# A change to a kernel

A Trainium2 kernel in Tile for eight cores. Each change is traced through the code before it is run; then its result is given, and at the end why.

## The inputs

From the reference program:

~~~python
D_MODEL = 2048
BATCH = 1
SEQ = 256
DEPTH = 1
GDN_HEADS = 8
GDN_DK = D_MODEL // 16
GDN_DV = D_MODEL // GDN_HEADS
GDN_QK = GDN_HEADS * GDN_DK
GDN_V = GDN_HEADS * GDN_DV
CONV_WIDTH = 4
RET_HEADS = 8
RET_DK = D_MODEL // 16
RET_DV = D_MODEL // RET_HEADS
RET_QK = RET_HEADS * RET_DK
RET_V = RET_HEADS * RET_DV
ROPE_BASE = 10000.0
CHUNK = 64
D_FF = ((8 * D_MODEL // 3 + 255) // 256) * 256
EPS = 1e-6
IN_SPLITS = (2 * GDN_QK + GDN_V, GDN_V, GDN_HEADS, GDN_HEADS,
             RET_QK, RET_QK, RET_V, RET_V, D_MODEL, D_MODEL)
N_IN = sum(IN_SPLITS)
kernel_name = "hybrid_gdn_retention_gated_merge"
_drawn_inputs = setup_float32
def setup_float32(seed: int = 0) -> dict:
    key = jax.random.key(0)
    ks = jax.random.split(key, 16)
    f32 = jnp.float32
    x = jax.random.normal(ks[0], (BATCH, SEQ, D_MODEL), f32)
    norm1_w = 1.0 + 0.02 * jax.random.normal(ks[1], (DEPTH, D_MODEL), f32)
    w_in = jax.random.normal(ks[2], (DEPTH, D_MODEL, N_IN), f32) * D_MODEL ** -0.5
    conv_w = jax.random.normal(ks[3], (DEPTH, CONV_WIDTH, 2 * GDN_QK + GDN_V), f32) * CONV_WIDTH ** -0.5
    a_log = jnp.log(jax.random.uniform(ks[4], (DEPTH, GDN_HEADS), f32, 1.0, 16.0))
    dt = jnp.exp(jax.random.uniform(ks[5], (DEPTH, GDN_HEADS), f32, float(np.log(1e-3)), float(np.log(1e-1))))
    dt_bias = dt + jnp.log(-jnp.expm1(-dt))
    gdn_norm_w = 1.0 + 0.02 * jax.random.normal(ks[6], (DEPTH, GDN_DV), f32)
    ret_norm_w = 1.0 + 0.02 * jax.random.normal(ks[7], (DEPTH, RET_V), f32)
    w_out = jax.random.normal(ks[8], (DEPTH, D_MODEL, D_MODEL), f32) * D_MODEL ** -0.5
    norm2_w = 1.0 + 0.02 * jax.random.normal(ks[9], (DEPTH, D_MODEL), f32)
    w_gate = jax.random.normal(ks[10], (DEPTH, D_MODEL, D_FF), f32) * D_MODEL ** -0.5
    w_up = jax.random.normal(ks[11], (DEPTH, D_MODEL, D_FF), f32) * D_MODEL ** -0.5
    w_down = jax.random.normal(ks[12], (DEPTH, D_FF, D_MODEL), f32) * D_FF ** -0.5
    norm_f_w = 1.0 + 0.02 * jax.random.normal(ks[13], (D_MODEL,), f32)
    return {"x": x, "norm1_w": norm1_w, "w_in": w_in, "conv_w": conv_w, "a_log": a_log,
            "dt_bias": dt_bias, "gdn_norm_w": gdn_norm_w, "ret_norm_w": ret_norm_w,
            "w_out": w_out, "norm2_w": norm2_w, "w_gate": w_gate, "w_up": w_up,
            "w_down": w_down, "norm_f_w": norm_f_w}
def setup_float32(seed=0):
    import zlib
    import numpy as np
    out = dict(_drawn_inputs(seed))
    spreads = {}
    factors = {'norm1_w': 3.097,
     'gdn_norm_w': 26.863,
     'ret_norm_w': 26.787,
     'norm2_w': 12.971,
     'norm_f_w': 7.703}
    for name, (base, spread) in spreads.items():
        noise = np.random.default_rng([zlib.crc32(name.encode()), seed]).standard_normal(out[name].shape)
        drawn = base * np.exp(spread * noise) if base else spread * noise
        out[name] = __import__('jax').numpy.asarray(drawn.astype(out[name].dtype))
    for name, factor in factors.items():
        out[name] = (out[name] * factor).astype(out[name].dtype)
    return out
def setup_inputs():
    return {k: jnp.asarray(v).astype(jnp.bfloat16) for k, v in setup_float32(0).items()}
~~~

## The kernel

This version passes the check below. Parts that the changes do not touch are left out, as marked.

~~~python
import heapq
from collections import deque
import numpy as np
import ml_dtypes
import concourse.bass as bass
import concourse.tile as tile
from concourse import mybir
BF = mybir.dt.bfloat16
F32 = mybir.dt.float32
A = mybir.AluOpType
AF = mybir.ActivationFunctionType
PE = mybir.EngineType.PE
# ... lines 13 to 15 left out
D = 2048
# ... lines 17 to 28 left out
def _const_tables():
    i = np.arange(128)[:, None]
    j = np.arange(128)[None, :]
    ident = (i == j).astype(np.float32)
    perm = np.zeros((128, 128), np.float32)
# ... lines 34 to 36 left out
    lev = np.zeros((128, 128), np.float32)
# ... lines 38 to 41 left out
    small = np.concatenate([lev, lev.T, perm], 1)
    inv = 10000.0 ** (-np.arange(0, 128, 2, dtype=np.float64) / 128)
    ang = np.arange(256, dtype=np.float64)[:, None] * inv[None, :]
    cos = np.concatenate([np.cos(ang), np.cos(ang)], 1).T
    sin = np.concatenate([np.sin(ang), np.sin(ang)], 1).T
    pos = np.arange(256, dtype=np.float64)[None, :]
    heads = []
    for h in range(8):
# ... lines 50 to 56 stand in the diff
class Pacer:
    def __init__(self):
        self.t = 0.0
        self.jobs = deque()
        self.due = []
        self.n = 0
    def at(self, delay, fn):
        self.n += 1
        heapq.heappush(self.due, (self.t + delay, self.n, fn))
# ... lines 66 to 68 left out
    def add(self, *jobs):
        self.jobs.extend(jobs)
    def step(self):
# ... lines 72 to 80 left out
    def fill(self, ns):
        end = self.t + ns
        while self.t < end and self.step():
            pass
    def until(self, cond):
        while not cond():
            if not self.step():
                if cond() or not self.due:
                    break
                t, _, fn = heapq.heappop(self.due)
                self.t = max(self.t, t)
                fn()
def kernel(tc: tile.TileContext, ins: dict, outs: list) -> None:
# ... lines 94 to 98 left out
    x = ins["x"]
    w_in = ins["w_in"]
    out = outs[0]
    V, S_, P_, T = nc.vector, nc.scalar, nc.gpsimd, nc.tensor
    pace = Pacer()
    with (
        tc.sbuf_pool(name="keep", bufs=1) as kp,
        tc.sbuf_pool(name="wpool", bufs=1) as wp,
        tc.sbuf_pool(name="work", bufs=1) as wk,
        tc.sbuf_pool(name="rot", bufs=2) as rt,
        tc.psum_pool(name="pd", bufs=3) as pd,
        tc.psum_pool(name="pg", bufs=1) as pg,
        tc.psum_pool(name="pm", bufs=3) as pm,
        tc.manual_schedule(engines={PE}),
    ):
# ... lines 114 to 116 left out
        with tc.collective(
            replica_groups=[list(range(8))], shared_outs=[s[:] for s in shared], sems=4
        ) as cc:
            def gather(idx, dst, src, cc=cc, ns=3000):
                inc = cc.remote_dma_broadcast_einops(
# ... lines 122 to 132 stand in the diff
                    nc.sync.dma_start(
                        xt[t][:, hf * 1024 : (hf + 1) * 1024],
                        x[0, t * 128 : (t + 1) * 128, hf * 1024 : (hf + 1) * 1024],
                    )
            stream = []
            def bulk(dst, src, flight=4):
                d = nc.sync.dma_start(dst, src)
                if len(stream) >= flight:
                    tc.add_manual_dep(
                        d.ins,
                        stream[-flight].ins.name,
                        mybir.DependencyInfo(
                            mybir.DependencyClass.Sync, mybir.DependencyReason.DATA
                        ),
                        reason="bulk in flight",
# ... lines 148 to 155 stand in the diff
            P_.dma_start(alog_b[:, 0:1], ins["a_log"][0:1, bass.ds(pid, 1)].to_broadcast([128, 1]))
            rows2 = wk.tile([4, 512], BF, name="rows2")
            for d0, c0, m in ((0, 1024, 128), (128, 0, 128), (256, 2048, 256)):
# ... lines 159 to 173 stand in the diff
            load_in(wc, 256, 2048, 256)
# ... lines 175 to 181 stand in the diff
            load_in(wt, 512, 12304, 256)
            load_in(wt, 768, 10256, 256)
            load_in(wt, 1024, 14352, 256)
            wo = wk.tile([128, 16, 256], BF, name="wo")
            for k0 in (0, 8):
                bulk(
                    wo[:, k0 : k0 + 8, :],
                    ins["w_out"][0, k0 * 128 : (k0 + 8) * 128, :].rearrange("(k p) c -> p k c", p=128),
                )
# ... lines 191 to 197 stand in the diff
            P_.memset(neghalf, -0.5)
            P_.memset(cst[:, 2:3], 1.0)
            ones = wk.tile([128, 1], BF, name="ones")
            P_.memset(ones[:], 1.0)
            identf = wk.tile([128, 128], F32, name="identf")
            P_.tensor_copy(identf[:], ident)
            S_.preload_act_table_set("natural_log_exp_and_others")
            rk_i = [None]
            def rsqrt(out_, in_, n):
                rk_i[0] = P_.tensor_tensor(out_, in_, cst[:, 0:n], A.pow)
            rows_ps = pm.tile([128, 16], BF, name="pmt")
            T.transpose(rows_ps[:], rows1[0:16, :], ident[0:16, 0:16])
            cols1 = wk.tile([128, 16], F32, name="cols1")
            V.tensor_copy(cols1[:], rows_ps[:])
            uT = wp.tile([128, 16, 256], BF, name="uT", offset=118784)
            st = wk.tile([128, 12], F32, name="st")
            ms, rs1, hr1 = st[:, 4:6], st[:, 6:8], st[:, 8:10]
            for hf in range(2):
                for t in range(2):
                    half = xt[t][:, hf * 1024 : (hf + 1) * 1024]
                    tp = pm.tile([128, 8, 128], BF, name="pmt")
                    for kk in range(8):
                        T.transpose(tp[:, kk, :], half[:, kk * 128 : (kk + 1) * 128], ident)
                    sq = wp.tile(
                        [128, 1024], BF, name=f"sq{hf}{t}", offset=65536 + 2048 * (2 * hf + t)
                    )
                    acc = st[:, 2 * hf + t : 2 * hf + t + 1]
                    if hf + t == 0:
                        V.scalar_tensor_tensor(sq[:], half, 1.0, half, A.mult, A.mult, accum_out=acc)
                    else:
                        S_.activation(sq[:], half, AF.Square, accum_out=acc)
                    if hf + t == 2:
                        V.tensor_tensor(ms, st[:, 0:2], st[:, 2:4], A.add)
                        V.tensor_scalar(ms, ms, 1.0 / D, EPS, A.mult, A.add)
# ... lines 232 to 240 left out
                    for kk in range(nv, 8):
                        k = hf * 8 + kk
                        S_.activation(
                            uT[:, k, t * 128 : (t + 1) * 128],
                            tp[:, kk, :],
                            AF.Copy,
                            scale=cols1[:, k : k + 1],
                        )
            def job_c(c0s, evacs):
                pss = [pd.tile([128, 256], F32, name="dps") for _ in c0s]
                for h8 in range(2):
                    for c0, ps in zip(c0s, pss):
                        for k in range(h8 * 8, h8 * 8 + 8):
                            T.matmul(
                                ps[:], wc[:, k, c0 : c0 + 128], uT[:, k, :], start=(k == 0), stop=(k == 15)
                            )
                            yield 131
                for ps, ev in zip(pss, evacs):
                    ev(ps)
            def job_t(t, c0, ev):
                ps = pd.tile([128, 256], F32, name="dps")
                for k in range(16):
                    T.matmul(
                        ps[:],
                        uT[:, k, t * 128 : (t + 1) * 128],
                        wt[:, k, c0 : c0 + 256],
# ... lines 267 to 270 left out
                ev(ps)
# ... lines 272 to 277 left out
            def conv_silu(ps, r0, dst, after, eng=V):
                pp = rt.tile([128, 256], F32, name="pp")
                V.tensor_tensor(pp[:], ps[:], rrow[:], A.mult)
                acc = rt.tile([128, 256], F32, name="cacc")
                eng.tensor_scalar(acc[:], pp[:], cols[:, r0 + 3 : r0 + 4], None, A.mult)
                for j in range(1, 4):
                    eng.scalar_tensor_tensor(
                        acc[:, j:256],
                        pp[:, 0 : 256 - j],
                        cols[:, r0 + 3 - j : r0 + 4 - j],
                        acc[:, j:256],
                        A.mult,
                        A.add,
                    )
                with tc.issue_after(last[after].ins):
                    return S_.activation(dst, acc[:], AF.Silu)
            def ev_k(ps):
# ... lines 295 to 304 left out
                for i in range(4):
                    T.transpose(
                        cv_ps[:, 4 * i : 4 * i + 4], rows2[:, i * 128 : (i + 1) * 128], ident[0:4, 0:4]
# ... lines 308 to 310 left out
                last["silu_k"] = conv_silu(ps, 0, ksT[:], "ln")
            def ev_q(ps):
                conv_silu(ps, 4, qsT[:], "exp")
            def ev_v(j):
                return lambda ps: conv_silu(ps, 8 + 4 * j, vsT[:, j, :], "exp")
            pace.add(job_c([0], [ev_k]))
            pace.fill(8 * 131)
            ab_ps = pm.tile([128, 2, 16], F32, name="pmt")
            for t in range(2):
                for k in range(16):
                    T.matmul(
                        ab_ps[:, t, :],
                        uT[:, k, t * 128 : (t + 1) * 128],
                        wab[:, k, :],
# ... lines 325 to 340 left out
            V.tensor_scalar(xa, ab[:, :, 1], alog[:, 1:2], None, A.add)
            V.scalar_tensor_tensor(sp, xa, -1.0, xa, A.mult, A.min)
            S_.activation(sp, sp, AF.Exp)
            S_.activation(ea, alog[:, 0:1], AF.Exp)
            S_.activation(beta, ab[:, :, 0], AF.Exp, scale=-1.0)
            V.tensor_scalar(sp, sp, 1.0, None, A.add)
            ln_i = S_.activation(sp, sp, AF.Ln)
            last["ln"] = ln_i
            with tc.issue_after(ln_i.ins):
                S_.preload_act_table_set("silu_and_others")
            V.scalar_tensor_tensor(sp, xa, 0.0, sp, A.max, A.add)
            V.tensor_scalar(g, sp, ea, -1.0, A.mult, A.mult)
            V.tensor_scalar(beta, beta, 1.0, None, A.add)
            V.reciprocal(beta, beta)
# ... lines 355 to 360 stand in the diff
                    V.tensor_tensor(raw[:], ps[:], rrow[:], A.mult)
                    t1 = rt.tile([128, 256], BF, name="rt1", bufs=1)
                    P_.tensor_tensor(t1[:], raw[:], rotab[:, 512 * s : 512 * s + 256], A.mult)
                    def g_():
                        pr = pm.tile([128, 256], F32, name="pmt")
                        T.matmul(pr[:], perm, raw[:], start=True, stop=True)
                        t2 = rt.tile([128, 256], BF, name="rt2", bufs=1)
                        V.tensor_tensor(t2[:], pr[:], rotab[:, 512 * s + 256 : 512 * s + 512], A.mult)
                        V.tensor_tensor(rot[s][:], t1[:], t2[:], A.add)
                        ready.add(s)
                        if len(ready) == 2:
                            pace.at(1300, scores)
                    pace.at(800, g_)
                return f
            def scores():
# ... lines 376 to 382 left out
                ready.add("sc")
                for fn in waiting:
                    pace.at(1800, fn)
            waiting = []
            rv = [wk.tile([128, 256], BF, name=f"rv{t}") for t in range(2)]
            pb = [wk.tile([128, 256], BF, name=f"pb{t}") for t in range(2)]
            def ev_rv(t):
                def f(ps):
                    S_.activation(rv[t][:], ps[:], AF.Copy, scale=st[:, 6 + t : 7 + t])
                    if "sc" in ready:
                        pace.at(1500, lambda: ob(t))
                    else:
                        waiting.append(lambda: ob(t))
                return f
            def ob(t):
# ... lines 398 to 403 left out
                bst = rt.tile([128, 6], F32, name="bst")
                V.bn_stats(bst[:], ob_ps[:])
                mv = rt.tile([128, 4], F32, name="mv")
                V.bn_aggr(mv[:, 0:2], bst[:])
                V.tensor_scalar(mv[:, 2:3], mv[:, 1:2], EPS, None, A.add)
                rsqrt(mv[:, 3:4], mv[:, 2:3], 1)
# ... lines 410 to 415 stand in the diff
                def f(ps):
                    if i % 2 == 0:
                        S_.activation(gt[t][i][:], ps[:], AF.Silu, scale=st[:, 6 + t : 7 + t])
                    else:
                        S_.activation(gt[t][i][:], ps[:], AF.Tanh, scale=st[:, 8 + t : 9 + t])
# ... lines 421 to 433 stand in the diff
                                T.transpose(
                                    mx_ps[:, j * 128 : (j + 1) * 128], mx[:, j * 128 : (j + 1) * 128], ident
                                )
                            mxT = wk.tile([128, 256], BF, name=f"mxT{t}")
# ... lines 438 to 444 stand in the diff
            cols2 = wk.tile([128, 2], F32, name="cols2")
            xoT = wk.tile([128, 2, 256], BF, name="xoT")
            def out_proj(t):
                ps = pd.tile([128, 2, 128], F32, name="dps")
                for j in range(2):
                    for k in range(16):
                        T.matmul(
                            ps[:, j, :],
# ... lines 453 to 457 left out
                pace.t += 2100
                V.tensor_tensor(h1[t][:], ps[:], xoT[:, :, t * 128 : (t + 1) * 128], A.add)
                sq = rt.tile([128, 2, 128], BF, name="hsq")
                S_.activation(sq[:], h1[t][:], AF.Square)
                hpay = wk.tile([128, 257], BF, name=f"hpay{t}")
                for j in range(2):
                    V.tensor_scalar(
                        hpay[:, j * 128 : (j + 1) * 128], h1[t][:, j, :], cols2[:, j : j + 1], None, A.mult
                    )
                def send():
# ... lines 468 to 471 left out
                    gather(2 + t, hall[t], hpay[:])
                    ready.add(("hall", t))
                pace.at(900, send)
            def rstd2(t):
                r2 = rt.tile([128, 4], F32, name="r2")
                V.reduce_sum(r2[:, 0:1], hall[t][:, :, 256:257], axis=mybir.AxisListType.XY)
                V.tensor_scalar(r2[:, 1:2], r2[:, 0:1], 1.0 / D, EPS, A.mult, A.add)
# ... lines 479 to 484 left out
            pace.until(lambda: not pace.jobs)
            pace.add(
# ... lines 487 to 504 left out
            P_.tensor_scalar(muif[:], levT, -1.0, None, A.is_ge)
            P_.tensor_scalar(mui, levT, -1.0, None, A.is_ge)
            P_.tensor_scalar(msl, lev, 0.0, None, A.is_ge)
            mk = {l: wk.tile([128, 256], BF, name=f"mk{l}") for l in (2, 3, 4)}
            for l in mk:
                P_.tensor_scalar(mk[l][:], small[:, 0:256], float(l), None, A.is_equal)
            pace.fill(1500)
# ... lines 512 to 523 left out
            dd = wp.tile([128, 2, 256], F32, name="dd", offset=110592)
# ... lines 525 to 529 left out
            lexp = wp.tile([128, 2, 256], BF, name="lexp", offset=110592 + 2048)
# ... lines 531 to 550 left out
            P_.tensor_tensor(
# ... lines 552 to 557 left out
            def sumsq(src, o, eng):
                sqk = rt.tile([128, 256], BF, name="sqk")
                eng.tensor_tensor(sqk[:], src[:], src[:], A.mult)
# ... lines 561 to 570 left out
            pace.fill(1500)
            kk_ps = pm.tile([128, 2, 128], F32, name="pmt")
            for t in range(2):
                ts = slice(t * 128, (t + 1) * 128)
                T.matmul(kk_ps[:, t, :], ksT[:, ts], ksT[:, ts], start=True, stop=True)
            mm_kss = sumsq(ksT, 0, V)
            pace.fill(500)
# ... lines 578 to 581 left out
            V.tensor_scalar(kss, ss_ps[:, 0:2], EPS, None, A.add)
            V.reciprocal(rk2, kss)
# ... lines 584 to 593 left out
            wfb = wk.tile([128, 256], BF, name="wfb")
            xo = wk.tile([128, 2, 256], BF, name="xo")
            rows3 = wk.tile([2, 128], BF, name="rows3")
            with tc.issue_after(last["rk"].ins):
                P_.dma_start(gw[:], ins["gdn_norm_w"][0:1, :].to_broadcast([128, 256]))
                P_.dma_start(rw[:], ins["ret_norm_w"][0:1, :].to_broadcast([128, 256]))
                P_.dma_start(
                    wfb[:], ins["norm_f_w"][:].rearrange("(o c) -> o c", o=1).to_broadcast([128, 256])
                )
                P_.dma_start(
                    xo[:], x[0, :, bass.ds(pid * 256, 256)].rearrange("(t p) c -> p t c", p=128)
                )
                P_.dma_start(rows3[:], ins["norm2_w"][0, :].rearrange("(k c) -> k c", c=128))
            V.tensor_tensor(br, beta, rk, A.mult)
            V.tensor_tensor(cB, nbr[:, 1:2], eg[:, 1:2], A.mult)
            pace.fill(2400)
            ant_ps = pm.tile([128, 2, 128], BF, name="pmt")
            for t in range(2):
                T.transpose(ant_ps[:, t, :], an[:, t, :], ident)
# ... lines 613 to 615 left out
            def level(l, eng, tr):
                c = wp.tile(
# ... lines 618 to 620 left out
                    offset=(116224 if tr else 113664) + 512 * l,
                )
                src, lv = (ant, levT) if tr else (an, lev)
                if eng is P_:
                    P_.tensor_tensor(
                        c[:],
                        mk[l][:, 128 * tr : 128 * tr + 128].unsqueeze(1).to_broadcast([128, 2, 128]),
                        src[:],
                        A.mult,
                    )
                else:
                    V.scalar_tensor_tensor(
                        c[:], lv.unsqueeze(1).to_broadcast([128, 2, 128]), float(l), src[:], A.is_equal, A.mult
                    )
                (clt if tr else cl)[l] = c
# ... lines 636 to 654 stand in the diff
            P2 = wk.tile([128, 2, 128], BF, name="P2")
            P2T = wk.tile([128, 2, 128], BF, name="P2T")
            V.tensor_copy(P2[:], gx[:, 0:2, :])
            S_.copy(P2T[:], gy[:, 0:2, :])
            X = rt.tile([128, 2, 128], BF, name="X")
# ... lines 660 to 677 stand in the diff
                if l < 4:
# ... lines 679 to 690 stand in the diff
            bv = [wk.tile([128, 256], BF, name=f"bv{t}") for t in range(2)]
            def v_side(t):
                v_ps = pm.tile([128, 256], BF, name="pmt")
                for j in range(2):
                    T.transpose(
                        v_ps[:, j * 128 : (j + 1) * 128], vsT[:, j, t * 128 : (t + 1) * 128], ident
# ... lines 697 to 701 left out
                T.transpose(kt_ps[:], ksT[:, 0:128], ident)
                V.tensor_scalar(kSc[:], kt_ps[:], ek, None, A.mult)
            def q_side():
                qk_ps = pm.tile([128, 2, 128], F32, name="pmt")
                for t in range(2):
                    ts = slice(t * 128, (t + 1) * 128)
                    T.matmul(qk_ps[:, t, :], ksT[:, ts], qsT[:, ts], start=True, stop=True)
                V.tensor_tensor(attT[:], qk_ps[:], lm[:, 1, :, :], A.mult)
                P_.tensor_tensor(qgB[:], qsT[:, 128:256], egrow[:], A.mult)
                sumsq(qsT, 2, P_)()
# ... lines 712 to 718 stand in the diff
                V.tensor_copy(ZY[:], gy[:, 0:2, :])
                if not lastl:
# ... lines 721 to 741 stand in the diff
            V.tensor_copy(uA[:], u_ps[:])
            q_side()
            pace.fill(500)
            s_ps = pm.tile([128, 256], F32, name="pmt")
            T.matmul(s_ps[:], kSc[:], uA[:], start=True, stop=True)
            St = wk.tile([128, 256], BF, name="S")
# ... lines 748 to 754 stand in the diff
                    junk[:], oa[:], 1.0, oa[:], A.mult, A.mult, accum_out=ra[:, t : t + 1]
                )
                V.tensor_scalar(
# ... lines 758 to 783 stand in the diff
                ("w_up", 0, 384, 768),
                ("w_gate", 384, 704, 384),
                ("w_up", 384, 640, 768 + 384),
                ("w_up", 640, 704, 704),
            ):
                step = 4 if hi - lo > 64 else 16
                for k0 in range(0, 16, step):
                    bulk(
                        wgu[:, k0 : k0 + step, dst0 : dst0 + hi - lo],
# ... lines 793 to 804 stand in the diff
                    for j in range(2):
                        T.transpose(
                            xo_ps[:, j, t * 128 : (t + 1) * 128], xo[:, t, j * 128 : (j + 1) * 128], ident
                        )
                V.tensor_copy(xoT[:], xo_ps[:])
                c2_ps = pm.tile([128, 2], BF, name="pmt")
                T.transpose(c2_ps[:], rows3[:], ident[0:2, 0:2])
                V.tensor_copy(cols2[:], c2_ps[:])
            pace.at(2500, own_cols)
# ... lines 814 to 822 stand in the diff
                for s in range(n):
                    for k in range(16):
                        c0 = s * 768 + m * 128
                        T.matmul(
                            ps[:, s, :],
                            wgu[:, k, c0 : c0 + 128],
# ... lines 829 to 833 left out
                def ev():
                    rsb = rs2[t][:].unsqueeze(1).to_broadcast([128, n, 128])
                    gu = rt.tile([128, n, 128], BF, name=f"gu{n}")
                    V.tensor_tensor(gu[:], ps[:], rsb, A.mult)
                    sg = rt.tile([128, 128], BF, name="sg")
                    if n == 2:
# ... lines 840 to 847 stand in the diff
                if m == 0:
                    pace.at(900, ev0)
                else:
                    ev()
                ready.add(("gu", t, m))
            rs_mm = {}
            if ("hall", 0) not in ready:
                pace.until(lambda: ("hall", 0) in ready)
            rs_mm[0] = rstd2(0)
            order = (0, 1, 2, 5, 3, 4)
            pace.add(*[job_gu(0, m) for m in order])
# ... lines 859 to 867 stand in the diff
            pace.add(*[job_gu(1, m) for m in order])
            pace.until(lambda: not pace.jobs)
            gather(1, aall[1], apay[1][:].rearrange("p m t -> p (m t)"), cc2, 6000)
            epsc = wk.tile([128, 1], F32, name="epsc")
# ... lines 872 to 933 stand in the diff
~~~

## The check

Each version is built for the chip and then run in the instruction-level simulator with its race detector on. The run must end, and the outputs must be finite and agree with the reference within bounds. A version can fail by a data race, a semaphore race, a deadlock, NaN or inf, wrong values, a read of memory that it has not written, or a refusal by the build. The simulator fills memory that was never written with NaN and refuses most reads of bytes that still belong to an earlier tile. Tile gives a tile its slot at its first write; tiles of one tag take their slots in the order in which the code first writes them, while other ready work may be reordered; a deadlock over slots is found when the kernel is built. The race detector takes semaphore waits and drains, with what follows from them, as order. Queue order serves between TensorE's matmuls and transposes, except in the row-tile case below; on another engine it does not order a compute instruction's write after an earlier compute instruction's read, whatever the distance. It also counts as data races, when nothing orders them, two engines on one PSUM bank and 32-partition quadrant, reads included; two matmuls from different row tiles of one tiling mode into one bank and quadrant; and two Pool instructions in which different Q7 cores both read or both write the same 16 partitions, the cores being counted from each operand's start partition. A wait on an engine's compute instruction covers its earlier compute instructions. Most reads of SBUF or PSUM bytes last written under another tensor's name are refused, padding included.

## Change 1, to the kernel above

~~~diff
--- before.py
+++ after.py
@@ -50,7 +50,8 @@
         lg = np.log1p(-(2.0 ** (-5.0 - h)))
         gq = np.exp(pos * lg)
         gk = np.exp(-pos * lg) * 128.0**-0.5
-        heads.append(np.concatenate([cos * gq, sin * gq, cos * gk, sin * gk], 1))
+        own_half = (np.arange(128)[:, None] // 64 == h % 2).astype(np.float64)
+        heads.append(np.concatenate([cos * gq, sin * gq, cos * gk, sin * gk, own_half], 1))
     heads = np.stack(heads)
     b = lambda a: np.ascontiguousarray(a.astype(ml_dtypes.bfloat16))
     return b(ident), b(small), b(heads)
@@ -122,11 +123,11 @@
                     dst[:], src, remote_sem=cc.sems[idx], repeat="R p f -> S p R f"
                 )
                 cc.wait_inc(cc.sems[idx], inc, acquire=[dst[:]], expected_ns=ns)
+            rows1 = wk.tile([16, 128], BF, name="rows1")
+            S_.dma_start(rows1[0:16, :], ins["norm1_w"][0, :].rearrange("(k c) -> k c", c=128))
             ident_t = wk.tile([128, 128], BF, name="ident")
             S_.dma_start(ident_t[:], ident_d[:, :])
             ident = ident_t[:]
-            rows1 = wk.tile([16, 128], BF, name="rows1")
-            S_.dma_start(rows1[0:16, :], ins["norm1_w"][0, :].rearrange("(k c) -> k c", c=128))
             xt = [wp.tile([128, D], BF, name=f"x{t}", offset=110592 + 4096 * t) for t in range(2)]
             for hf in range(2):
                 for t in range(2):
@@ -148,8 +149,6 @@
                     )
                 stream.append(d)
                 return d
-            wab = wk.tile([128, 16, 16], BF, name="wab")
-            bulk(wab[:], w_in[0, :, 6144:6160].rearrange("(k p) c -> p k c", p=128))
             pid = nc.partition_id()
             alog_b = wk.tile([128, 2], BF, name="alog_b")
             P_.dma_start(alog_b[:, 1:2], ins["dt_bias"][0:1, bass.ds(pid, 1)].to_broadcast([128, 1]))
@@ -159,15 +158,18 @@
                 P_.dma_start(rows2[:, d0 : d0 + m], ins["conv_w"][0, :, bass.ds(pid * m + c0, m)])
             wc = wp.tile([128, 16, 768], BF, name="wc", offset=0)
             wt = wp.tile([128, 16, 1280], BF, name="wt", offset=24576)
-            def load_in(dst, c0, off, n, step=8):
-                for k0 in range(0, 16, step):
+            def load_in(dst, c0, off, n, ks=(0, 8), step=8):
+                for k0 in ks:
                     bulk(
                         dst[:, k0 : k0 + step, c0 : c0 + n],
                         w_in[0, k0 * 128 : (k0 + step) * 128, bass.ds(off + pid * n, n)].rearrange(
                             "(k p) c -> p k c", p=128
                         ),
                     )
-            load_in(wc, 0, 1024, 128)
+            load_in(wc, 0, 1024, 128, (0,))
+            wab = wk.tile([128, 16, 16], BF, name="wab")
+            bulk(wab[:], w_in[0, :, 6144:6160].rearrange("(k p) c -> p k c", p=128))
+            load_in(wc, 0, 1024, 128, (8,))
             small = wk.tile([128, 384], BF, name="small")
             bulk(small[:], small_d[:, :])
             lev, levT, perm = (small[:, 128 * i : 128 * i + 128] for i in range(3))
@@ -175,7 +177,7 @@
             load_in(wt, 0, 8208, 256)
             load_in(wc, 128, 0, 128)
             load_in(wc, 512, 6160, 128)
-            rotab = wk.tile([128, 1024], BF, name="rotab")
+            rotab = wk.tile([128, 1025], BF, name="rotab")
             bulk(rotab[:], heads_d[bass.ds(pid, 1), :, :].rearrange("o p c -> p (o c)"))
             load_in(wt, 256, 4096, 256)
             load_in(wc, 640, 7184, 128)
@@ -191,7 +193,7 @@
             warm = wp.tile([128, 512], BF, name="warm", offset=118784)
             V.memset(warm[:], 0.0)
             warm_ps = pd.tile([128, 512], F32, name="dps")
-            for _ in range(7):
+            for _ in range(5):
                 T.matmul(warm_ps[:], warm[:, 0:128], warm[:], start=True, stop=True)
             cst = wk.tile([128, 4], F32, name="cst")
             neghalf = cst[:, 0:2]
@@ -355,6 +357,17 @@
             rot = [wk.tile([128, 256], BF, name=f"rot{s}") for s in range(2)]
             sc = wk.tile([128, 384], BF, name="sc")
             ready = set()
+            pend = []
+            def when(keys, fn):
+                if all(k in ready for k in keys):
+                    fn()
+                else:
+                    pend.append((keys, fn))
+            def mark(key):
+                ready.add(key)
+                for it in [p for p in pend if all(k in ready for k in p[0])]:
+                    pend.remove(it)
+                    it[1]()
             def ev_r(s):
                 def f(ps):
                     raw = rt.tile([128, 256], BF, name="rraw", bufs=1)
@@ -410,6 +423,7 @@
                 obn = rt.tile([128, 256], BF, name="obn")
                 V.tensor_scalar(obn[:], ob_ps[:], mv[:, 0:1], mv[:, 3:4], A.subtract, A.mult)
                 V.scalar_tensor_tensor(pb[t][:], obn[:], 0.5, rw[:], A.mult, A.mult)
+                mark(("pb", t))
             gt = [[wk.tile([128, 256], BF, name=f"gt{i}{t}") for i in range(4)] for t in range(2)]
             pa = [wk.tile([128, 256], BF, name=f"pa{t}") for t in range(2)]
             def ev_g(t, i):
@@ -421,13 +435,14 @@
                     if i == 1:
                         m1 = rt.tile([128, 256], BF, name="m1")
                         V.scalar_tensor_tensor(m1[:], gt[t][1][:], 1.0, gt[t][0][:], A.add, A.mult)
-                        V.tensor_tensor(gt[t][0][:], m1[:], pa[t][:], A.mult)
+                        def prod():
+                            V.tensor_tensor(gt[t][0][:], m1[:], pa[t][:], A.mult)
+                            mark(("ga", t))
+                        when([("pa", t)], prod)
                     if i == 3:
                         mb = rt.tile([128, 256], BF, name="mb")
                         V.scalar_tensor_tensor(mb[:], gt[t][3][:], 1.0, gt[t][2][:], A.add, A.mult)
-                        V.tensor_tensor(mb[:], mb[:], pb[t][:], A.mult)
                         mx = rt.tile([128, 256], BF, name="mx")
-                        V.tensor_tensor(mx[:], gt[t][0][:], mb[:], A.add)
                         def send():
                             mx_ps = pm.tile([128, 256], BF, name="pmt")
                             for j in range(2):
@@ -438,7 +453,11 @@
                             V.tensor_copy(mxT[:], mx_ps[:])
                             gather(t, mixall[t], mxT[:])
                             pace.at(4300, lambda: out_proj(t))
-                        pace.at(2000, send)
+                        def mix():
+                            V.tensor_tensor(mb[:], mb[:], pb[t][:], A.mult)
+                            V.tensor_tensor(mx[:], gt[t][0][:], mb[:], A.add)
+                            pace.at(2000, send)
+                        when([("ga", t), ("pb", t)], mix)
                 return f
             h1 = [wk.tile([128, 2, 128], BF, name=f"h1_{t}") for t in range(2)]
             rs2 = [wk.tile([128, 128], F32, name=f"rs2_{t}") for t in range(2)]
@@ -636,19 +655,17 @@
             level(0, V, False)
             level(0, V, True)
             identb = ident.unsqueeze(1).to_broadcast([128, 2, 128])
-            def mm2(ps, o, lhs, rhs, acc=None):
+            def mm2(ps, o, lhs, rhs):
                 for t in range(2):
-                    T.matmul(ps[:, o + t, :], lhs[:, t, :], rhs[:, t, :], start=True, stop=acc is None)
-                    if acc is not None:
-                        T.matmul(ps[:, o + t, :], ident, acc[:, t, :], start=False, stop=True)
-                pace.t += 150
+                    T.matmul(ps[:, o + t, :], lhs[:, t, :], rhs[:, t, :], start=True, stop=True)
+                pace.t += 130
             def pair():
                 return (
                     pg.tile([128, 4, 128], F32, name="gX"),
                     pg.tile([128, 4, 128], F32, name="gY"),
                 )
             P, PT = cl[0], clt[0]
-            pace.fill(1200)
+            pace.fill(1600)
             gx, gy = pair()
             mm2(gx, 0, PT, P)
             mm2(gy, 0, P, PT)
@@ -660,18 +677,21 @@
             Y = rt.tile([128, 2, 128], BF, name="Y")
             V.tensor_tensor(X[:], P[:], identb, A.add)
             V.tensor_tensor(Y[:], PT[:], identb, A.add)
-            pace.fill(1400)
+            pace.fill(1800)
             gx, gy = pair()
             mm2(gx, 0, P2T, P2)
             mm2(gy, 0, P2, P2T)
-            mm2(gx, 2, P2T, X, X)
-            mm2(gy, 2, P2, Y, Y)
-            P4X = wk.tile([128, 4, 128], BF, name="P4X")
-            P4Y = wk.tile([128, 4, 128], BF, name="P4Y")
-            V.tensor_copy(P4X[:], gx[:])
-            S_.copy(P4Y[:], gy[:])
-            P4, P4T = P4X[:, 0:2, :], P4Y[:, 0:2, :]
-            X, Y = P4X[:, 2:4, :], P4Y[:, 2:4, :]
+            mm2(gx, 2, P2T, X)
+            mm2(gy, 2, P2, Y)
+            P4 = wk.tile([128, 2, 128], BF, name="P4")
+            P4T = wk.tile([128, 2, 128], BF, name="P4T")
+            X2 = rt.tile([128, 2, 128], BF, name="X")
+            Y2 = rt.tile([128, 2, 128], BF, name="Y")
+            V.tensor_copy(P4[:], gx[:, 0:2, :])
+            S_.copy(P4T[:], gy[:, 0:2, :])
+            V.tensor_tensor(Y2[:], gy[:, 2:4, :], Y[:], A.add)
+            V.tensor_tensor(X2[:], gx[:, 2:4, :], X[:], A.add)
+            X, Y = X2, Y2
             for l in range(1, 5):
                 e = V if l < 2 else P_
                 level(l, e, False)
@@ -679,12 +699,13 @@
                     level(l, e, True)
             pace.fill(1000)
             gx, gy = pair()
-            mm2(gx, 0, P4T, X, X)
-            mm2(gy, 0, P4, Y, Y)
-            X = rt.tile([128, 2, 128], BF, name="X")
-            Y = rt.tile([128, 2, 128], BF, name="Y")
-            V.tensor_copy(X[:], gx[:, 0:2, :])
-            S_.copy(Y[:], gy[:, 0:2, :])
+            mm2(gx, 0, P4T, X)
+            mm2(gy, 0, P4, Y)
+            X2 = rt.tile([128, 2, 128], BF, name="X")
+            Y2 = rt.tile([128, 2, 128], BF, name="Y")
+            V.tensor_tensor(Y2[:], gy[:, 0:2, :], Y[:], A.add)
+            V.tensor_tensor(X2[:], gx[:, 0:2, :], X[:], A.add)
+            X, Y = X2, Y2
             attT = wk.tile([128, 2, 128], BF, name="attT")
             qgB = wk.tile([128, 128], BF, name="qgB")
             kSc = wk.tile([128, 128], BF, name="kSc")
@@ -712,7 +733,7 @@
                 V.tensor_scalar(qe[:], ss_ps[:, 2:4], EPS, 128.0 * EPS, A.add, A.mult)
             for l in range(1, 5):
                 lastl = l == 4
-                pace.fill(650)
+                pace.fill(800)
                 gx, gy = pair()
                 ZY = rt.tile([128, 2, 128], BF, name="ZY")
                 mm2(gy, 0, cl[l], Y)
@@ -721,21 +742,21 @@
                     ZX = rt.tile([128, 2, 128], BF, name="ZX")
                     mm2(gx, 0, clt[l], X)
                     S_.copy(ZX[:], gx[:, 0:2, :])
-                pace.fill(650)
+                pace.fill(800)
                 gx, gy = pair()
-                mm2(gy, 0, X, ZY, Y)
+                mm2(gy, 0, X, ZY)
                 Y2 = rt.tile([128, 2, 128], BF, name="Y")
-                V.tensor_copy(Y2[:], gy[:, 0:2, :])
+                V.tensor_tensor(Y2[:], gy[:, 0:2, :], Y[:], A.add)
                 if not lastl:
-                    mm2(gx, 0, Y, ZX, X)
+                    mm2(gx, 0, Y, ZX)
                     X2 = rt.tile([128, 2, 128], BF, name="X")
-                    S_.copy(X2[:], gx[:, 0:2, :])
+                    V.tensor_tensor(X2[:], gx[:, 0:2, :], X[:], A.add)
                     X = X2
                 Y = Y2
                 if l == 1:
                     pace.at(300, lambda: v_side(0))
                     pace.at(900, lambda: v_side(1))
-            pace.fill(650)
+            pace.fill(800)
             u_ps = pm.tile([128, 256], F32, name="pmt")
             T.matmul(u_ps[:], Y[:, 0, :], bv[0][:], start=True, stop=True)
             uA = wk.tile([128, 256], BF, name="uA")
@@ -748,7 +769,7 @@
             V.tensor_copy(St[:], s_ps[:])
             ra = wk.tile([128, 4], F32, name="ra")
             def oa_post(t, o_ps):
-                oa = rt.tile([128, 256], F32, name="oa", bufs=1)
+                oa = rt.tile([128, 256], F32, name="oa")
                 S_.copy(oa[:], o_ps[:])
                 junk = rt.tile([128, 256], BF, name="junk", bufs=1)
                 V.scalar_tensor_tensor(
@@ -758,26 +779,31 @@
                     ra[:, t : t + 1], ra[:, t : t + 1], 1.0 / 256, qe[:, t : t + 1], A.mult, A.add
                 )
                 rsqrt(ra[:, 2 + t : 3 + t], ra[:, t : t + 1], 1)
+                return oa
+            def oa_norm(t, oa):
                 V.tensor_scalar(oa[:], oa[:], ra[:, 2 + t : 3 + t], 0.5, A.mult, A.mult)
                 V.tensor_tensor(pa[t][:], oa[:], gw[:], A.mult)
+                mark(("pa", t))
             o_ps = pm.tile([128, 256], F32, name="pmt")
             T.matmul(o_ps[:], attT[:, 0, :], uA[:], start=True, stop=True)
-            oa_post(0, o_ps)
-            pace.fill(650)
+            oa0 = oa_post(0, o_ps)
+            pace.fill(800)
             ks_ps = pm.tile([128, 256], F32, name="pmt")
             T.matmul(ks_ps[:], ksT[:, 128:256], St[:], start=True, stop=True)
             rB = wk.tile([128, 256], BF, name="rB")
             V.scalar_tensor_tensor(rB[:], ks_ps[:], cB, bv[1][:], A.mult, A.add)
-            pace.fill(650)
+            pace.fill(800)
             ub_ps = pm.tile([128, 256], F32, name="pmt")
             T.matmul(ub_ps[:], Y[:, 1, :], rB[:], start=True, stop=True)
             uB = wk.tile([128, 256], BF, name="uB")
-            V.tensor_copy(uB[:], ub_ps[:])
-            pace.fill(650)
+            uB_i = V.tensor_copy(uB[:], ub_ps[:])
+            with tc.issue_after(uB_i.ins):
+                oa_norm(0, oa0)
+            pace.fill(800)
             o_ps = pm.tile([128, 256], F32, name="pmt")
             T.matmul(o_ps[:], qgB[:], St[:], start=True, stop=False)
             T.matmul(o_ps[:], attT[:, 1, :], uB[:], start=False, stop=True)
-            oa_post(1, o_ps)
+            oa_norm(1, oa_post(1, o_ps))
             wgu = wp.tile([128, 16, 2 * FF], BF, name="wgu", offset=65536)
             for nm, lo, hi, dst0 in (
                 ("w_gate", 0, 384, 0),
@@ -793,12 +819,15 @@
                         ins[nm][0, k0 * 128 : (k0 + step) * 128, lo:hi].rearrange("(k p) c -> p k c", p=128),
                         3,
                     )
-            wd = wp.tile([128, 8, 6, 256], BF, name="wd", offset=0)
+            wd = wp.tile([128, 8, 5, 256], BF, name="wd", offset=0)
+            wdp = wp.tile([128, 4, 256], BF, name="wdp", offset=20480)
             def load_wd():
                 wdv = ins["w_down"][0].rearrange("(r f) c -> r f c", r=8)
                 for r in range(8):
-                    bulk(wd[:, r, 0:5, :], wdv[r, 0:640, :].rearrange("(m p) c -> p m c", p=128), 3)
-                bulk(wd[64:128, :, 5, :], wdv[:, 640:704, :].rearrange("r p c -> p r c"), 3)
+                    bulk(wd[:, r, :, :], wdv[r, 0:640, :].rearrange("(m p) c -> p m c", p=128), 3)
+                wdo = wdv[:, 640:704, :].rearrange("(j two) f c -> two f j c", two=2)
+                for o in range(2):
+                    bulk(wdp[64 * o : 64 * o + 64, :, :], wdo[o], 3)
             def own_cols():
                 xo_ps = pm.tile([128, 2, 256], BF, name="pmt")
                 for t in range(2):
@@ -814,9 +843,9 @@
             pace.until(lambda: not pace.jobs)
             load_wd()
             apay = [wp.tile([128, 6, 128], BF, name=f"apay{t}", offset=118784 + 1536 * t) for t in range(2)]
-            fpt = [wp.tile([128, 257], BF, name=f"fp{t}", offset=121856 + 544 * t) for t in range(2)]
-            for t in range(2):
-                P_.memset(apay[t][0:64, 5, :], 0.0)
+            fpt = [wp.tile([128, 2, 129], BF, name=f"fp{t}", offset=121856 + 544 * t) for t in range(2)]
+            half = wk.tile([128, 1], F32, name="half")
+            V.tensor_copy(half[:], rotab[:, 1024:1025])
             def job_gu(t, m):
                 n = 2 if m < 5 else 1
                 ps = pd.tile([128, n, 128], F32, name="dps")
@@ -840,8 +869,19 @@
                         last["sg"] = S_.activation(sg[:], gu[:, 0, :], AF.Silu)
                         V.tensor_tensor(apay[t][:, m, :], sg[:], gu[:, 1, :], A.mult)
                     else:
-                        S_.activation(sg[64:128, :], gu[0:64, 0, :], AF.Silu)
-                        V.tensor_tensor(apay[t][64:128, 5, :], sg[64:128, :], gu[64:128, 0, :], A.mult)
+                        u2 = rt.tile([128, 128], BF, name="u2", bufs=1)
+                        V.tensor_copy(u2[0:64, :], gu[64:128, 0, :])
+                        for o, up in ((64, gu[64:128, 0, :]), (0, u2[0:64, :])):
+                            S_.activation(sg[o : o + 64, :], gu[0:64, 0, :], AF.Silu)
+                            V.scalar_tensor_tensor(
+                                apay[t][o : o + 64, 5, :],
+                                sg[o : o + 64, :],
+                                half[o : o + 64, :],
+                                up,
+                                A.mult,
+                                A.mult,
+                            )
+                    ready.add(("gu", t, m))
                 def ev0():
                     rs_mm[t]()
                     ev()
@@ -859,9 +899,9 @@
             pace.until(lambda: ("hall", 1) in ready)
             rs_mm[1] = rstd2(1)
         aall = [wp.tile([128, 8, 768], BF, name=f"aall{t}", offset=24576 + 12288 * t) for t in range(2)]
-        fall = [wp.tile([128, 8, 257], BF, name=f"fall{t}", offset=49152 + 4160 * t) for t in range(2)]
+        fall = [wp.tile([128, 2, 8, 129], BF, name=f"fall{t}", offset=49152 + 4160 * t) for t in range(2)]
         with tc.collective(
-            replica_groups=[list(range(8))], shared_outs=[s[:] for s in aall + fall], sems=4
+            replica_groups=[list(range(8))], shared_outs=[s[:] for s in aall + fall], sems=6
         ) as cc2:
             pace.until(lambda: not pace.jobs)
             gather(0, aall[0], apay[0][:].rearrange("p m t -> p (m t)"), cc2, 6000)
@@ -872,62 +912,50 @@
             V.memset(epsc[:], EPS)
             with tc.issue_after(last["sg"].ins):
                 S_.preload_act_table(AF.Sqrt)
-            fss = [wk.tile([128, 4], F32, name=f"fs{t}") for t in range(2)]
+            fss = [wk.tile([128, 5], F32, name=f"fs{t}") for t in range(2)]
+            def gather_y(t, j):
+                inc = cc2.remote_dma_broadcast_einops(
+                    fall[t][:, j, :, :], fpt[t][:, j, :], remote_sem=cc2.sems[2 + 2 * t + j], repeat="R p f -> S p R f"
+                )
+                cc2.wait_inc(cc2.sems[2 + 2 * t + j], inc, acquire=[fall[t][:, j, :, :]], expected_ns=3000)
             def down(t):
-                y = pd.tile([128, 256], F32, name="dps")
-                first = True
-                for r in range(8):
-                    for m in range(5):
-                        T.matmul(
-                            y[:],
-                            aall[t][:, r, m * 128 : (m + 1) * 128],
-                            wd[:, r, m, :],
-                            start=first,
-                            stop=False,
-                            skip_group_check=True,
-                        )
-                        first = False
-                for r in range(8):
-                    T.matmul(
-                        y[:],
-                        aall[t][64:128, r, 640:768],
-                        wd[64:128, r, 5, :],
-                        start=False,
-                        stop=False,
-                        skip_group_check=True,
-                    )
+                am = wp.tile([128, 4, 128], BF, name=f"am{t}", offset=123008 + 1024 * t)
+                ao = aall[t][:, :, 640:768].rearrange("p (j two) f -> p j two f", two=2)
+                V.tensor_tensor(am[:], ao[:, :, 0, :], ao[:, :, 1, :], A.add)
                 for j in range(2):
-                    T.matmul(
-                        y[:, j * 128 : (j + 1) * 128],
-                        h1[t][:, j, :],
-                        ident,
-                        start=False,
-                        stop=(j == 1),
-                        skip_group_check=True,
-                    )
-                return y
-            def send_y(t, y):
-                fp, fs = fpt[t], fss[t]
-                js = rt.tile([128, 256], BF, name="junk", bufs=1)
-                S_.activation(js[:], y[:], AF.Square, accum_out=fs[:, 0:1])
-                V.tensor_tensor(fp[:, 0:256], y[:], wfb[:], A.mult)
-                V.tensor_copy(fp[:, 256:257], fs[:, 0:1])
-                gather(2 + t, fall[t], fp[:], cc2)
+                    cs = slice(j * 128, (j + 1) * 128)
+                    y = pd.tile([128, 128], F32, name="dps")
+                    for i in range(44):
+                        r, m = divmod(i, 5)
+                        lhs = aall[t][:, r, m * 128 : (m + 1) * 128] if i < 40 else am[:, i - 40, :]
+                        rhs = wd[:, r, m, cs] if i < 40 else wdp[:, i - 40, cs]
+                        T.matmul(y[:], lhs, rhs, start=(i == 0), stop=False)
+                    T.matmul(y[:], h1[t][:, j, :], ident, start=False, stop=True)
+                    js = rt.tile([128, 128], BF, name="junk", bufs=1)
+                    V.tensor_tensor(fpt[t][:, j, 0:128], y[:], wfb[:, cs], A.mult)
+                    S_.activation(js[:], y[:], AF.Square, accum_out=fss[t][:, j : j + 1])
+                    V.tensor_copy(fpt[t][:, j, 128:129], fss[t][:, j : j + 1])
+                    gather_y(t, j)
             def final(t):
                 fs = fss[t]
-                V.reduce_sum(fs[:, 1:2], fall[t][:, :, 256:257], axis=mybir.AxisListType.XY)
-                S_.activation(fs[:, 2:3], fs[:, 1:2], AF.Sqrt, scale=1.0 / D, bias=epsc[:])
-                V.reciprocal(fs[:, 3:4], fs[:, 2:3])
+                V.reduce_sum(fs[:, 2:3], fall[t][:, :, :, 128:129], axis=mybir.AxisListType.XYZ)
+                S_.activation(fs[:, 3:4], fs[:, 2:3], AF.Sqrt, scale=1.0 / D, bias=epsc[:])
+                V.reciprocal(fs[:, 4:5], fs[:, 3:4])
                 fin = wp.tile([128, 8, 256], BF, name=f"fin{t}", offset=110592 + 4096 * t)
                 ov = out[0, t * 128 : (t + 1) * 128, :].rearrange("p (r c) -> p r c", r=8)
-                S_.activation(fin[:, 5:8, :], fall[t][:, 5:8, 0:256], AF.Copy, scale=fs[:, 3:4])
-                S_.dma_start(ov[:, 5:8, :], fin[:, 5:8, :])
-                for lo, hi in ((0, 3), (3, 5)):
-                    V.tensor_scalar(fin[:, lo:hi, :], fall[t][:, lo:hi, 0:256], fs[:, 3:4], None, A.mult)
-                    nc.sync.dma_start(ov[:, lo:hi, :], fin[:, lo:hi, :])
-            with tc.manual_schedule(engines={mybir.EngineType.DVE, mybir.EngineType.Activation, mybir.EngineType.Pool}):
-                send_y(0, down(0))
-                y1 = down(1)
+                fv = fin[:].rearrange("p r (j c) -> p r j c", j=2)
+                fa = fall[t][:].rearrange("p j r c -> p r j c")
+                for eng, lo, hi in ((V, 0, 1), (S_, 5, 6), (V, 1, 3), (S_, 6, 8), (V, 3, 5)):
+                    src = fa[:, lo:hi, :, 0:128]
+                    if eng is V:
+                        V.tensor_scalar(fv[:, lo:hi], src, fs[:, 4:5], None, A.mult)
+                    else:
+                        S_.activation(fv[:, lo:hi], src, AF.Copy, scale=fs[:, 4:5])
+                    (S_ if lo == 6 else nc.sync).dma_start(ov[:, lo:hi, :], fin[:, lo:hi, :])
+            with tc.manual_schedule(
+                engines={mybir.EngineType.DVE, mybir.EngineType.Activation, mybir.EngineType.Pool}
+            ):
+                down(0)
+                down(1)
                 final(0)
-                send_y(1, y1)
                 final(1)
~~~

### Trace

1. Hunks in order.
 - `own_half` makes each heads row 4·256+1 = 1025 wide.
 - `rows1` and `ident` DMAs swap order on ACT.
 - `load_in` gains `ks`; the `wab` load moves between the two halves of `wc` columns 0:128.
 - `rotab` grows to 1025; the warm loop drops to 5.
 - `when`/`mark`/`pend` gate the product with `pa` and the mix with `pb`.
 - `mm2` loses its identity accumulate; X and Y sums move to VectorE; `P4`, `P4T` become own tiles.
 - Fill lengths change; `oa` gets 2 slots; `oa_norm` is split off, the first behind `uB_i`.
 - `wd` becomes 8×5 blocks plus `wdp`; `half`, `u2` replace the Pool memset of `apay`.
 - `fall` is [128,2,8,129]; `cc2` has 6 sems; `fss` has 5 columns.
 - `down` works in two column halves with `am`; `final` is re-split in five pieces.

2. Early loads. `load_in(wc, 0, 1024, 128, (0,))` writes k 0..7, the `(8,)` call k 8..15; together they equal the old range. The other printed `load_in` calls pass four arguments, so the new parameter ahead of `step` shifts nothing. `wab` is written in full before the `ab_ps` matmuls read it. Closed.

3. Does `ready` now break `if len(ready) == 2`? `mark` adds `("pa", t)`, `("pb", t)`, `("ga", t)` to the same set. `("pb", t)` comes from `ob`, which is only scheduled after `ready.add("sc")`, so after both rotaries. `("ga", t)` needs `("pa", t)`. `("pa", 0)` first comes in `oa_norm(0, oa0)`. Printed fills ahead of it: 1500+1500+500+2400+1600+1800+1000, then four levels of 1600, then 800+500+800+800, which is 19,600 ns, plus 130 per `mm2`, and left-out lines may hold more. A job over one column block is 16·131 = 2096 ns, so the fills cover about nine such jobs by then. The job order is in left-out lines 487 to 504; the loads put the rotary weights (`wc` 512 and 640) ahead of most gate weights, and `v_side` at level 1 needs the v jobs early. The margin is real but not provable from the printed lines; no printed line puts a mark first.

4. Can `mark` remove an item twice? The outer snapshot for `("pa", t)` holds only `prod`, whose nested `mark(("ga", t))` may run `mix`; `mix` needs `ga`, so it was not in the outer snapshot. `mark(("pb", t))` can hold only `mix`. `pend.remove(it)` therefore always finds its item.

5. Slots with the deferral. `m1`, `mb`, `mx` are each made once per t, two in all, in `rt` with 2 slots, so holding `m1` until `pa` blocks no later tile. `mx` is first written in `mix` and `send` is queued from `mix`, so the transposes follow the write in trace order. `oa0` is held over `uB` while the second `oa` takes the other slot. The edge from `uB_i` to `oa_norm` is harmless: `uB` depends on `ub_ps`, `rB` and `Y`, none of which reads `pa` or `oa`.

6. Inverse products. Before, `ident`ᵀ·X was accumulated in PSUM; now `V.tensor_tensor(X2[:], gx[:, 2:4, :], X[:], A.add)` gives the same sum. Each matmul has start and stop set. The Trainium skill's PSUM page says `first_mm` clears bits over the bank, not data, so the four single-matmul columns of `gx` stay intact.
 `S_.copy(P4T[:], gy[:, 0:2, :])` and the VectorE add of `gy[:, 2:4, :]` read one bank from two engines. Is that a conflict? Both touch one PSUM tile, and Tile serialises same-bank accesses by two engines within a tensor. Closed. The add has one PSUM input, which is legal.

7. X and Y rotation, 2 slots. First X in slot 0, X2 in 1, the next in 0: the first X's readers (`mm2(gx, 2, P2T, X)` and its add) precede that write and do not depend on it. In a level, Y2 takes the slot of the Y before last, while `mm2(gx, 0, Y, ZX)` still reads the current Y in the other slot. The next level's Y2 takes that slot after this matmul. At l = 4 only Y is produced, and `Y[:, 0, :]` and `Y[:, 1, :]` are read. No cycle.

8. Odd block of the MLP. For m = 5, `ps` holds gate in partitions 0:64 and up in 64:128 (w_up 640:704 lands at 704). `u2[0:64]` copies up from partitions 64:128. For o = 64, `sg`, `half` and `gu` all start at 64; for o = 0, `sg`, `half` and `u2` start at 0. So no VectorE inputs start in different quadrants. Both halves of `apay[t][:, 5, :]` are written, which covers the removed memset. `half` is copied in full from column 1024 of `rotab`, whose row comes by `bass.ds(pid, 1)`. The width declared for `heads_d` is in a left-out line.
 Even cores keep 0:64, odd cores 64:128, the other half being a finite value times 0.

9. `am` adds ranks 2j and 2j+1 of `aall` columns 640:768: partitions 0:64 come from the even rank, 64:128 from the odd. `wdp[64*o : 64*o + 64]` takes `wdo[o]`, whose [f, j, c] is rank 2j+o, rows 640:704. The contraction matches. All `wdp` partitions are written by the two DMAs.

10. Byte ranges in `wp`. `wd` 8·5·512 = 20,480, ending where `wdp` starts; `wdp` ends at 22,528, below `aall` at 24,576. `aall` ends at 49,152; `fall` is 2·8·129·2 = 4128 within a stride of 4160. `fpt` is 516 within 544, the last ending at 122,916; `am` is 123,008 to 125,056, inside the old `uT` range (to 126,976), whose readers are the first-phase jobs and the `ab_ps` matmuls. No printed live tile overlaps. `P4X` and `P4Y` give back 1024 bytes net against the extra `oa` slot, so growth is a few hundred bytes.

11. `down`. Trips: i = 0 gives r 0, m 0 with start; i = 39 gives r 7, m 4; i = 40..43 use `am` and `wdp`; the residual ends with stop. All operands have 128 rows, so the former 64-row tiles into the same bank are gone. `y` rotates over 3 `dps` slots with four tiles; the fourth waits for VectorE and ACT reads of the first, which need no later matmul. VectorE and ACT reading one `y` are again serialised within a tensor.

12. Gathers. `2 + 2 * t + j` is 2, 3, 4, 5, with 0 and 1 for `aall`; `sems=6` fits and each semaphore has one use. `fall[t][:, j, :, :]` is [128,8,129], the same rank as the old destination. The source half is fully written: 0:128 from `y`, 128 from `fss`. While j = 0 is being sent, VectorE writes only j = 1's bytes. Each wait acquires its own half, and `final` reads both.

13. `final`. The sum runs over 2 halves × 8 ranks into fp32 column 2; columns 3 and 4 follow. The ranges 0:1, 5:6, 1:3, 6:8, 3:5 cover 0:8 once. `src` has three free dims, within the 4-D pattern that the skill's SBUF page gives. `fv` and `fa` place (r, j, c) alike. In the manual order both `down` calls come before `final(0)`, so every core sends all it owes before it waits on the results; no cross-core cycle appears.

14. Weighing. No certain fault was found. The residual risks are the shared `ready` length test in step 3, the unseen `heads_d` width, and the builder's treatment of 4-D shared outputs. The riskiest new access is the read of `apay` block 5 by the gather without its memset; it closes with `for o, up in ((64, gu[64:128, 0, :]), (0, u2[0:64, :])):`. The forecast is that the version passes.

Verdict before the run: it passes the check (chance of passing: 80 in 100).

### Result

The version passed the check.

## Why change 1 passed

A near version read memory that it had not written, or went out of bounds:

~~~text
concourse.bass_interp.WorkerFailure: Worker process crashed during simulation: 1 (exit code 1), 2 (exit code 1), 3 (exit code 1), 4 (exit code 1), 5 (exit code 1), 6 (exit code 1), 7 (exit code 1), 8 (exit code 1)
Worker 1 raised RuntimeError: Attempt to read data for sbuf tensor pa0_340 (id: 56) accessed memory that's uninitialized
(The other workers' errors are in this exception's `raised`, and on stderr.)
~~~

From that version to this one (the hunks that bear on the fault; one other is left out):

~~~diff
--- before.py
+++ after.py
@@ -358,4 +358,15 @@
             sc = wk.tile([128, 384], BF, name="sc")
             ready = set()
+            pend = []
+            def when(keys, fn):
+                if all(k in ready for k in keys):
+                    fn()
+                else:
+                    pend.append((keys, fn))
+            def mark(key):
+                ready.add(key)
+                for it in [p for p in pend if all(k in ready for k in p[0])]:
+                    pend.remove(it)
+                    it[1]()
             def ev_r(s):
                 def f(ps):
@@ -424,11 +436,12 @@
                         m1 = rt.tile([128, 256], BF, name="m1")
                         V.scalar_tensor_tensor(m1[:], gt[t][1][:], 1.0, gt[t][0][:], A.add, A.mult)
-                        V.tensor_tensor(gt[t][0][:], m1[:], pa[t][:], A.mult)
+                        def prod():
+                            V.tensor_tensor(gt[t][0][:], m1[:], pa[t][:], A.mult)
+                            mark(("ga", t))
+                        when([("pa", t)], prod)
                     if i == 3:
                         mb = rt.tile([128, 256], BF, name="mb")
                         V.scalar_tensor_tensor(mb[:], gt[t][3][:], 1.0, gt[t][2][:], A.add, A.mult)
-                        V.tensor_tensor(mb[:], mb[:], pb[t][:], A.mult)
                         mx = rt.tile([128, 256], BF, name="mx")
-                        V.tensor_tensor(mx[:], gt[t][0][:], mb[:], A.add)
                         def send():
                             mx_ps = pm.tile([128, 256], BF, name="pmt")
@@ -441,5 +454,9 @@
                             gather(t, mixall[t], mxT[:])
                             pace.at(4300, lambda: out_proj(t))
-                        pace.at(2000, send)
+                        def mix():
+                            V.tensor_tensor(mb[:], mb[:], pb[t][:], A.mult)
+                            V.tensor_tensor(mx[:], gt[t][0][:], mb[:], A.add)
+                            pace.at(2000, send)
+                        when([("ga", t), ("pb", t)], mix)
                 return f
             h1 = [wk.tile([128, 2, 128], BF, name=f"h1_{t}") for t in range(2)]
@@ -767,4 +784,5 @@
                 V.tensor_scalar(oa[:], oa[:], ra[:, 2 + t : 3 + t], 0.5, A.mult, A.mult)
                 V.tensor_tensor(pa[t][:], oa[:], gw[:], A.mult)
+                mark(("pa", t))
             o_ps = pm.tile([128, 256], F32, name="pmt")
             T.matmul(o_ps[:], attT[:, 0, :], uA[:], start=True, stop=True)
~~~

The easiest place to break was the gate product's read of `pa[t]`. The gate jobs run from the Pacer's queue at whatever fill reaches them, while `pa[t]` is written only in `oa_norm`, by `V.tensor_tensor(pa[t][:], oa[:], gw[:], A.mult)`. If the evacuation for `i == 1` is emitted before that line, the read precedes the write in program text, and Tile can only order a read after a write already traced.

The near version did this unconditionally: `V.tensor_tensor(gt[t][0][:], m1[:], pa[t][:], A.mult)` inside `ev_g`. Its message names `pa0_340` as uninitialized, so some reader of `pa0` ran before its write; that product is the only printed reader.

Here `when([("pa", t)], prod)` holds the product until `mark(("pa", t))`, which stands directly after the write. `mix` likewise waits for `("ga", t)` and `("pb", t)`, and `send` is queued only from `mix`, so the transposes of `mx` come after its write. In the kernel before the change, only pacing protected the read: its fills were shorter and its chain reached `oa_post` early enough. The rule comes from the check's text and the message: a version can fail by a read of memory that it has not written, as the near version did at `pa0`.

On a chip. No chip run of this version is shown, and a pass in the simulator leaves that open.

The trace in hindsight. The forecast was right. Steps 4 and 5 trace the deferral that decided it, but treat it as snapshot and slot safety; the closing step named the `apay` read as riskiest, where the near run shows `pa`.

Step 3's "19,600 ns" holds: 1500+1500+500+2400+1600+1800+1000 = 10,300, plus 6400 for the four levels, plus 800+500+800+800 = 2900, and all of these fills stand ahead of `oa_norm(0, oa0)`. Step 10's "`P4X` and `P4Y` give back 1024 bytes net" holds too: 2048 against 1024. 

Step 3 rested on the left-out job order, step 8 on the unseen `heads_d` width; the pass settles both, and the doubt over 4-D shared outputs.

To carry over. When a change lengthens or reorders paced fills, check for each callback that the writer of every tile it reads has already been emitted, and look for an explicit gate such as `when`/`mark` instead of relying on the delays.
